# A change to a kernel

A Trainium2 kernel in raw Bass. Each change is traced through the code before it is run; then its result is given, and at the end why.

## The inputs

From the reference program:

~~~python
D_MODEL = 1024
BATCH = 1
SEQ = 2048
DEPTH = 1
ATTN_HEADS = 8
ATTN_KV_HEADS = 2
ATTN_HEAD_DIM = 64
ATTN_GROUP = ATTN_HEADS // ATTN_KV_HEADS
WINDOW = 128
ATTN_BLOCK = 128
ROT_DIM = ATTN_HEAD_DIM // 4
ROPE_THETA = 500000.0
ATTN_Q_WIDTH = ATTN_HEADS * ATTN_HEAD_DIM
ATTN_KV_WIDTH = ATTN_KV_HEADS * ATTN_HEAD_DIM
DN_HEADS = 4
DN_KEY_DIM = 128
DN_VAL_DIM = 128
DN_CONV = 4
DN_CHUNK = 64
DN_K_WIDTH = DN_HEADS * DN_KEY_DIM
DN_V_WIDTH = DN_HEADS * DN_VAL_DIM
DN_CONV_DIM = 2 * DN_K_WIDTH + DN_V_WIDTH
MIX_WIDTH = ATTN_Q_WIDTH + DN_V_WIDTH
FFN_HIDDEN = ((-(-8 * D_MODEL // 3) + 255) // 256) * 256
NORM_EPS = 1e-6
IN_SPLIT_SIZES = (ATTN_Q_WIDTH, ATTN_KV_WIDTH, ATTN_KV_WIDTH, DN_CONV_DIM,
                  DN_HEADS, DN_HEADS, DN_V_WIDTH, D_MODEL, D_MODEL)
IN_WIDTH = sum(IN_SPLIT_SIZES)
kernel_name = "hybrid_swa_sink_gdn_swiglu_adaln"
F32 = jnp.float32
_drawn_inputs = setup_inputs
def setup_inputs(seed: int = 0) -> dict:
    key = jax.random.key(seed)
    ks = jax.random.split(key, 24)
    D = D_MODEL
    def nrm(k, shape, fan_in):
        return jax.random.normal(k, shape, F32) * (fan_in ** -0.5)
    def gain(k, shape):
        return 1.0 + 0.02 * jax.random.normal(k, shape, F32)
    x = jax.random.normal(ks[0], (BATCH, SEQ, D), F32)
    c = jax.random.normal(ks[1], (BATCH, D), F32)
    offset = jax.random.randint(ks[2], (BATCH, 1), 0, 4096, dtype=jnp.int32)
    positions = offset + jnp.arange(SEQ, dtype=jnp.int32)[None, :]
    dt = jnp.exp(jax.random.uniform(ks[13], (DEPTH, DN_HEADS), F32,
                                    jnp.log(0.001), jnp.log(0.1)))
    return {
        "x": x,
        "c": c,
        "positions": positions,
        "ada_w": nrm(ks[3], (DEPTH, D, 6 * D), D),
        "ada_b": 0.01 * jax.random.normal(ks[4], (DEPTH, 6 * D), F32),
        "norm1_g": gain(ks[5], (DEPTH, D)),
        "w_in": nrm(ks[6], (DEPTH, D, IN_WIDTH), D),
        "conv_w": nrm(ks[7], (DEPTH, DN_CONV, 1, DN_CONV_DIM), DN_CONV),
        "q_norm_g": gain(ks[8], (DEPTH, ATTN_HEAD_DIM)),
        "k_norm_g": gain(ks[9], (DEPTH, ATTN_HEAD_DIM)),
        "sinks": 0.5 * jax.random.normal(ks[10], (DEPTH, ATTN_HEADS), F32),
        "a_log": jnp.log(jax.random.uniform(ks[11], (DEPTH, DN_HEADS), F32, 1.0, 16.0)),
        "dt_bias": dt + jnp.log(-jnp.expm1(-dt)),
        "dn_norm_g": gain(ks[12], (DEPTH, DN_VAL_DIM)),
        "w_branch": nrm(ks[14], (DEPTH, MIX_WIDTH, D), ATTN_Q_WIDTH),
        "w_out": nrm(ks[15], (DEPTH, D, D), D),
        "norm2_g": gain(ks[16], (DEPTH, D)),
        "w_gate_up": nrm(ks[17], (DEPTH, D, 2 * FFN_HIDDEN), D),
        "w_down": nrm(ks[18], (DEPTH, FFN_HIDDEN, D), FFN_HIDDEN),
    }
def setup_inputs(seed=0):
    import zlib
    import numpy as np
    out = dict(_drawn_inputs(seed))
    spreads = {}
    factors = {'ada_b': 3.852,
     'norm1_g': 6.297,
     'q_norm_g': 36.043,
     'k_norm_g': 33.046,
     'sinks': 200.0,
     'dn_norm_g': 22.564,
     'norm2_g': 15.323}
    for name, (base, spread) in spreads.items():
        noise = np.random.default_rng([zlib.crc32(name.encode()), seed]).standard_normal(out[name].shape)
        drawn = base * np.exp(spread * noise) if base else spread * noise
        out[name] = __import__('jax').numpy.asarray(drawn.astype(out[name].dtype))
    for name, factor in factors.items():
        out[name] = (out[name] * factor).astype(out[name].dtype)
    return out
~~~

## The kernel

This version passes the check below. Parts that the changes do not touch are left out, as marked.

~~~python
import concourse.bass as bass
from concourse import mybir
import numpy as np
P = 128
D = 1024
SEQ = 2048
HEADS, KV_HEADS, HEAD_DIM = 8, 2, 64
GROUP = HEADS // KV_HEADS
ROT = HEAD_DIM // 4
THETA = 500000.0
DN_HEADS, DN_DIM, TAPS = 4, 128, 4
FFN = 2816
EPS = 1e-6
KD = D // P
BLK = 512
# ... lines 16 to 18 left out
ATW = QKW + KV_HEADS * HEAD_DIM
# ... lines 20 to 35 left out
U_AT = U_DN + DNT
U_Z = U_AT + 2 * (ATW // 256)
U_GATE = U_Z + 4
U_BRANCH = U_GATE + 2 * KD
# ... lines 40 to 46 left out
J_AT = J_DN + DNT
J_Z = J_AT + 2 * 3
J_GATE = J_Z + 4
J_BRANCH = J_GATE + 2 * KD
# ... lines 51 to 69 left out
def sequence():
    units, banks = [], []
    for b in range(NB):
# ... lines 73 to 76 left out
        units += [(U_Z + h, "bank") for h in range(DN_HEADS)]
        units += [(U_GATE + i, "bank") for i in range(2 * KD)] + [(U_BRANCH + i, "two banks") for i in range(KD)]
# ... lines 79 to 82 left out
def emptied(b, j, who):
    return BANKS[:b * J_PER + j].count(who)
# ... lines 85 to 114 left out
N_GATE = len(GATE_ORDER)
DOWN_PRODUCTS = (1, 2, 6, 5, 7, 3, 4)
# ... lines 117 to 136 left out
def sum_tasks():
    first = (2, 3, 10, 11, 12, 13, 14, 5) + tuple(range(15, N_GATE))
    order = [(GATE_ORDER[n][0], {2: "c11", 3: "c12", 7: "c22", 4: "hid"}[GATE_ORDER[n][1]])
             for n in first if GATE_ORDER[n][1] in (2, 3, 7, 4)]
# ... lines 141 to 143 left out
    def __init__(self, sem, per, before=0):
        self.sem, self.per, self.before = sem, per, before
    def at(self, b, n):
        return b * self.per + (self.before + n)
def layer_program(nc, x, cond, pos, ada_w, ada_bc, g1, g2, qkg, sinks, a_log, dt_bias, conv_w,
# ... lines 149 to 164 left out
    h_hi, o = at("h_hi", [P, KD, BLK], fp32r, zone1)
    h_lo, top[0] = at("h_lo", [P, KD, BLK], fp32r, o)
# ... lines 167 to 369 left out
    def sig(name, per, before=0):
# ... lines 371 to 432 left out
    parked = [sig(f"parked{k}", 128) for k in range(2)]
# ... lines 434 to 488 left out
    with nc.Block() as block:
        @block.sync
        def _(sp):
# ... lines 492 to 575 left out
            for b in range(NB):
                for u in range(U_PER):
                    if u in (U_Z + 2, U_GATE, U_GATE + 2, U_GATE + 4):
                        park(b, (u - U_Z - 2) // 2)
                    if u == U_GATE + 4:
                        gather(b)
                    if u == U_GATE + 11:
                        write_images(b)
                    if u == U_GATE + 6:
# ... lines 585 to 588 left out
                    if u == U_GATE + 12:
# ... lines 590 to 675 left out
                def load_residual(k):
                    side, first = ((0, 0), (1, 0), (1, 4), (0, 4))[k]
                    part = slice(first, first + 4)
# ... lines 679 to 717 left out
        def _(pool):
# ... lines 719 to 733 left out
            def keep(ap, pattern, base, mult, op=ALU.is_ge):
                pool.affine_select(out=ap, in_=ap, compare_op=op, fill=0.0, base=base, pattern=pattern,
# ... lines 736 to 818 left out
        def _(act):
# ... lines 820 to 830 left out
            def split(b, u):
                s = slot(b, u)
                if b * U_PER + u >= NB * U_PER:
                    return
                act.wait_ge(w_loaded[s], 16 * ((b * U_PER + u) // RING + 1))
                unit_used(b, u - RING)
                if b == 2 and u < RING:
                    act.wait_ge(p_used.sem, p_used.at(0, (229, 231, 227)[u]))
                act.activation(w_hi[s][:, :], w_raw[s][:, :], ACT.Copy).then_inc(w_high.sem, 1)
# ... lines 840 to 847 left out
            def norm_high(which, k):
                mod, source = (1, xs[:, k, :]) if which in (2, 6) else (0, nf[:, k % 2, :])
                act.wait_ge(n_scaled.sem, n_scaled.at(which, k + 1))
                act.activation(h_hi[:, k, :], source, ACT.Identity, bias=mod_b[:, mod, k:k + 1]).then_inc(n_high.sem, 1)
# ... lines 852 to 924 left out
            def store_quarter(b, k):
                be = b // 2
                side, first, done = ((0, 0, 8), (1, 0, 24), (1, 4, 20), (0, 4, 28))[k]
                for c in range(2):
                    part = slice(first + 2 * c, first + 2 * c + 2)
# ... lines 930 to 952 left out
            split(0, 0)
            act.wait_ge(ada_read, 2)
            norm_high(N_OPEN, 0)
            split(0, 1)
# ... lines 957 to 970 left out
            for b in range(NB):
                split(b, 2)
                channel_out(b, 0)
                split(b, 3)
# ... lines 975 to 979 left out
                for c in range(DNT + 1):
# ... lines 981 to 985 left out
                    if 2 <= c < DNT:
                        split(b, c + 2)
# ... lines 988 to 1016 left out
                def z_out(h):
                    act.wait_ge(full.sem, full.at(b, J_Z + h + 1))
                    act.activation(z_act[:, h, :], bank(J_Z + h), ACT.Silu).then_inc(a_evac, 1)
# ... lines 1020 to 1023 left out
                    act.activation(t_sq[:, 0:4, :], m(0), ACT.Square)
                    act.activation(t_sq[:, 4:8, :], m(1), ACT.Square).then_inc(d_sq.sem, 1)
                    if t:
                        act.wait_ge(q_decayed.sem, q_decayed.at(b, t))
                    act.activation(t_E[:, :, :], m(3), ACT.Exp)
                    if t >= 2:
                        act.wait_ge(parked[t % 2].sem, parked[t % 2].at(b, 64))
                    for h in range(DN_HEADS):
                        last = act.activation(st_kd[t % 2][:, h, :], m(1)[:, h, :], ACT.Copy, scale=g_ed[:, t, h:h + 1])
                    last.then_inc(kd_ready.sem, 1)
                def key_decays(t):
                    act.wait_ge(masked.sem, masked.at(b, t + 1))
                    for h in range(DN_HEADS):
                        last = act.activation(t_dT[:, h, :], m(3)[:, h, :], ACT.Exp, bias=g_ngc[:, t, h:h + 1])
                    last.then_inc(decays.sem, 1)
                split(b, U_AT + 2)
                features(0)
                split(b, U_AT + 3)
                token_out(0)
                split(b, U_AT + 4)
                key_decays(0)
                features(1)
                split(b, U_AT + 5)
                token_out(1)
                split(b, U_Z)
                key_decays(1)
                features(2)
                split(b, U_Z + 1)
                token_out(2)
                split(b, U_Z + 2)
                act.drain()
                squares(0)
                key_decays(2)
                z_out(0)
                features(3)
                split(b, U_Z + 3)
                z_out(1)
# ... lines 1061 to 1068 stand in the diff
                    act.activation(kT[t % 2][:, :], m(1)[:, 0, :], ACT.Copy).then_inc(qT_ready.sem, 1)
                def own_scores(t, g):
                    act.wait_ge(scores.sem, scores.at(b, 2 * t + g + 1))
                    act.activation(by_parity(sc[:, 4 * g:4 * g + 4, 0:P]), halves(0), ACT.Copy).then_inc(own_copied.sem, 1)
                def exponentials(t, g):
                    act.wait_ge(maxed.sem, maxed.at(b, 2 * t + g + 1))
                    for h in range(4 * g, 4 * g + 4):
                        last = act.activation(sc[:, h, :], sc[:, h, :], ACT.Exp, bias=a_mx[:, h:h + 1],
                                              accum_out=a_sm[:, h:h + 1])
                    last.then_inc(exped.sem, 1)
                def normalise(t, g):
                    act.wait_ge(summed.sem, summed.at(b, 2 * t + g + 1))
                    for h in range(4 * g, 4 * g + 4):
                        last = act.activation(sc[:, h, 0:P], sc[:, h, 0:P], ACT.Copy, scale=a_sm[:, h:h + 1])
                    last.then_inc(probs_ready.sem, 1)
                def begin_inverse():
                    act.wait_ge(f_ready.sem, f_ready.at(b, NT))
                    flat = inv_c[:, :, :].rearrange("p r c -> p (r c)")
                    act.activation(inv_c[:, :, :], ones[0:NBASE * NC, 0:BASE].unsqueeze(1).to_broadcast([NBASE * NC, BASE, BASE]),
                                   ACT.Copy, scale=0.0)
                    act.drain()
                    act.activation(flat[:, 0:BASE * BASE:BASE + 1], ones[0:NBASE * NC, 0:BASE], ACT.Copy).then_inc(begun.sem, 1)
                def end_inverse():
                    act.wait_ge(inverted.sem, inverted.at(b, 1))
                    act.activation(nt_c[:, :, :], inv_c[:, :, :].rearrange("p r c -> p c r"), ACT.Copy
                                   ).then_inc(transposed.sem, 1)
                def attention_out(t):
                    act.wait_ge(attn_out.sem, attn_out.at(b, t + 1))
                    act.activation(oT[:, 0:4, t * P:t * P + P], m(0), ACT.Copy).then_inc(attn_saved.sem, 1)
                def gate_out(i):
                    act.wait_ge(full.sem, full.at(b, J_GATE + i + 1))
                    act.activation(gates[:, i, :], bank(J_GATE + i), ACT.Copy).then_inc(a_evac, 1)
                def keep_x(t):
                    act.wait_ge(x_prod.sem, x_prod.at(b, t + 1))
                    act.activation(block_of(lc_x, 1, 0, BASE), block_of(chain(t), 1, 0, BASE), ACT.Copy)
                    act.activation(block_of(lc_x, 3, 2, BASE), block_of(chain(t), 3, 2, BASE), ACT.Copy
                                   ).then_inc(x_ready.sem, 1)
                def keep_x2(t):
                    act.wait_ge(x2_prod.sem, x2_prod.at(b, t + 1))
                    act.activation(block_of(lc_x, 1, 0, 64), block_of(chain(t), 1, 0, 64), ACT.Copy).then_inc(x2_ready.sem, 1)
                def new_values(t):
                    act.wait_ge(z_prod.sem, z_prod.at(b, t + 1))
                    for h in range(DN_HEADS):
                        last = act.activation(lc_v[:, h, :], m(2)[:, h, :], ACT.Copy, scale=g_br[:, t, h:h + 1])
                    last.then_inc(v_ready.sem, 1)
                def out_squares(t):
                    act.wait_ge(kv_prod.sem, kv_prod.at(b, t + 1))
                    act.activation(lc_v[:, :, :], m(3), ACT.Square).then_inc(o_sq.sem, 1)
# ... lines 1117 to 1123 stand in the diff
                        begin_inverse()
# ... lines 1125 to 1144 stand in the diff
                    g, c = 4 + 2 * t, t - 2
                    split_gate(g)
                    keep_qk(t)
                    keep_x(c)
                    own_scores(t, 0)
                    gate_out(g)
                    keep_x2(c)
                    own_scores(t, 1)
                    for half in range(2):
                        exponentials(t, half)
                    normalise(t, 0)
                    new_values(c)
                    normalise(t, 1)
                    split_gate(g + 1)
                    out_squares(c)
                    gate_out(g + 1)
                    attention_out(t)
                split_gate(12)
                keep_x(2)
                keep_x2(2)
                gate_out(12)
                keep_x(3)
                new_values(2)
                split_gate(13)
                out_squares(2)
                keep_x2(3)
                act.activation(oA_hi[:, :, :], oT[:, 0:4, :], ACT.Copy).then_inc(oT_high.sem, 1)
                gate_out(13)
                split_gate(14)
                new_values(3)
                out_squares(3)
                gate_out(14)
                split_gate(15)
                gate_out(15)
                act.activation(v_prev[:, :], proj[:, NT - 1, QKW:ATW], ACT.Copy)
                act.wait_ge(dn_saved.sem, dn_saved.at(b, NT))
                act.activation(oD_hi[:, :, :], oT[:, 4:8, :], ACT.Copy).then_inc(oT_high.sem, 1)
                for i in range(KD + 1):
                    if i < KD:
                        split(b, U_BRANCH + i + 2)
# ... lines 1185 to 1193 left out
                split(b, U_OUT + 2)
                for i in range(8):
# ... lines 1196 to 1200 left out
                    if i < 5 or (b % 2 == 0 and i < 7):
                        split(b, U_OUT + i + 3)
# ... lines 1203 to 1270 left out
                if b < LAST:
                    split(b + 1, 0)
                    split(b + 1, 1)
                store_quarter(b, 3)
        @block.vector
        def _(dve):
# ... lines 1277 to 1304 left out
            def split(b, u):
                s = slot(b, u)
                if b * U_PER + u >= NB * U_PER:
                    return
                dve.wait_ge(w_high.sem, b * U_PER + (u + 1))
                dve.tensor_tensor(w_lo[s][:, :], w_raw[s][:, :], w_hi[s][:, :].bitcast(fp32), ALU.subtract
                                  ).then_inc(w_ready.sem, 1)
# ... lines 1312 to 1327 left out
            def norm_low(which, k):
                mod, source = (1, xs[:, k, :]) if which in (2, 6) else (0, nf[:, k % 2, :])
                dve.wait_ge(n_high.sem, n_high.at(rank_of(which), k + 1))
                dve.scalar_tensor_tensor(h_lo[:, k, :], source, mod_b[:, mod, k:k + 1], h_hi[:, k, :].bitcast(fp32),
# ... lines 1332 to 1378 left out
            split(0, 0)
            first_low(0)
            first_scale(1)
            split(0, 1)
# ... lines 1383 to 1479 left out
            def add_down(be, p):
                first = 4 * DOWN_PRODUCTS.index(p)
# ... lines 1482 to 1554 left out
            for b in range(NB):
# ... lines 1556 to 1597 left out
                split(b, 2)
# ... lines 1599 to 1602 left out
                for c in range(DNT):
                    if c >= 2:
                        split(b, c + 2)
                    elif c == 1:
                        split(b, 3)
# ... lines 1608 to 1641 left out
                    dve.drain()
                    dve.tensor_tensor(g_br[:, t, :], g_b[:, t, :], d_rk[:, :], ALU.mult)
                    dve.tensor_tensor(g_nbr[:, t, :], g_nb[:, t, :], d_rk[:, :], ALU.mult)
                    if t >= 2:
                        dve.wait_ge(parked[t % 2].sem, parked[t % 2].at(b, 64))
                    dve.wait_ge(d_root.sem, d_root.at(b, t + 1))
                    dve.tensor_tensor(st_vr[t % 2][:, :, :], m(2), over_heads(d_rt[:, :]), ALU.mult
                                      ).then_inc(vr_ready.sem, 1)
                def key_products(t):
                    dve.drain()
                    dve.wait_ge(gram.sem, gram.at(b, t + 1))
                    dve.wait_ge(decays.sem, decays.at(b, t + 1))
                    for h in range(DN_HEADS):
                        dve.scalar_tensor_tensor(st_nt[t % 2][:, h, :], m(0)[:, h, :], g_nbr[:, t, h:h + 1], t_dT[:, h, :],
                                                 ALU.mult, ALU.mult)
                    dve.tensor_tensor(st_at[t % 2][:, :, :], m(1), t_dT[:, :, :], ALU.mult).then_inc(f_ready.sem, 1)
                    q_cols = qkv[:, 0:4, HALO + t * P:HALO + t * P + P]
                    dve.tensor_tensor(q_cols, q_cols, t_E[:, :, :], ALU.mult).then_inc(q_decayed.sem, 1)
                dve.wait_ge(gc_high.sem, gc_high.at(b, 1))
                dve.tensor_tensor(gc_diag[32:GCK, :, :], gc_full[32:GCK, :, :], gc_diag[32:GCK, :, :].bitcast(fp32), ALU.subtract
                                  ).then_inc(gc_ready.sem, 1)
                split(b, U_AT + 2)
                dve.wait_ge(g_all.sem, g_all.at(b, 1))
                dve.tensor_scalar(g_negc[:, :, :], g_egc[:, :, :], -1.0, None, ALU.mult)
                if b < 2:
                    ada_sums(4 + 4 * b)
                key_norms(0)
                for t in range(NT):
                    split(b, U_AT + 2 * t + 3)
                    split(b, U_AT + 2 * t + 4)
                    key_products(t)
                    if b < 2:
                        modulation(4 + 4 * b + t)
                    if t < NT - 1:
                        if b < 2:
                            ada_sums(5 + 4 * b + t)
# ... lines 1678 to 1684 stand in the diff
                def max_scores(t, g):
                    wait_alone(dve, own_copied, own_copied.at(b, 2 * t + g + 1))
                    older = halves(1)
                    if t == 0 and b == 0:
                        if g:
                            dve.drain()
                        dve.tensor_scalar(by_parity(prev_sc[:, :, :]), older, neg_first[:, 0:1], None, ALU.add)
                        dve.drain()
                        older = by_parity(prev_sc[:, :, :])
                    dve.copy_predicated(out=by_parity(sc[:, 4 * g:4 * g + 4, 0:P]),
                                        mask=m_prev[:, :].unsqueeze(1).unsqueeze(1).to_broadcast([P, 2, 2, P]),
                                        data=older)
                    dve.drain()
                    dve.tensor_reduce(a_mx[:, 4 * g:4 * g + 4], sc[:, 4 * g:4 * g + 4, :], AX.X, ALU.max)
                    dve.drain()
                    dve.tensor_scalar(a_mx[:, 4 * g:4 * g + 4], a_mx[:, 4 * g:4 * g + 4], -1.0, None, ALU.mult
                                      ).then_inc(maxed.sem, 1)
                def split_probs(t, g):
                    dve.wait_ge(probs_turned.sem, probs_turned.at(b, 2 * t + g + 1))
                    dve.tensor_tensor(pT[g][0][:, :, :], m(g), each_head(tri[:, :]), ALU.mult)
                    dve.tensor_tensor(pT[g][1][:, :, :], m(g), each_head(gtm[:, :]), ALU.mult).then_inc(probsT_ready.sem, 1)
                def sweep(c):
                    n, w = BASE - 1 - c, c + 1
                    step = tmp_c[:, 0:n * w].rearrange("p (r c) -> p r c", c=w)
                    dve.drain()
                    dve.tensor_tensor(step, nt_c[:, c, c + 1:BASE].unsqueeze(2).to_broadcast([NBASE * NC, n, w]),
                                      inv_c[:, c:c + 1, 0:w].to_broadcast([NBASE * NC, n, w]), ALU.mult)
                    dve.drain()
                    return dve.tensor_tensor(inv_c[:, c + 1:BASE, 0:w], inv_c[:, c + 1:BASE, 0:w], step, ALU.add)
                def sweeps(first, count):
                    for c in range(first, first + count):
                        last = sweep(c)
                    if first + count == BASE - 1:
                        last.then_inc(inverted.sem, 1)
                def merge_t(t):
                    dve.wait_ge(y_prod.sem, y_prod.at(b, t + 1))
                    for kept, r, c in ((lc_t, 1, 0), (lc_u, 2, 3), (lc_u, 0, 1)):
                        last = dve.tensor_copy(block_of(kept[t % 2], r, c, BASE), block_of(chain(t), r, c, BASE))
                    last.then_inc(t_merged.sem, 1)
                def residual(t):
                    dve.wait_ge(ks_prod.sem, ks_prod.at(b, t + 1))
                    dve.wait_ge(vr_loaded.sem, vr_loaded.at(b, 16 * (t + 1)))
                    for h in range(DN_HEADS):
                        last = dve.scalar_tensor_tensor(lc_r[:, h, :], m(2)[:, h, :], g_negc[:, t, h:h + 1], lc_r[:, h, :],
                                                        ALU.mult, ALU.add)
                    last.then_inc(r_ready.sem, 1)
                def merge_u(t):
                    dve.wait_ge(up_prod.sem, up_prod.at(b, t + 1))
                    dve.tensor_copy(block_of(lc_u[t % 2], 0, 1, 64), block_of(chain(t), 0, 1, 64)).then_inc(u_merged.sem, 1)
                def update_state(t):
                    dve.wait_ge(kv_prod.sem, kv_prod.at(b, t + 1))
                    for h in range(DN_HEADS):
                        last = dve.scalar_tensor_tensor(state[:, h, :], state[:, h, :], g_dl[:, t, h:h + 1], m(2)[:, h, :],
                                                        ALU.mult, ALU.add)
                    last.then_inc(s_ready.sem, 1)
                def out_mean(t):
                    dve.wait_ge(o_sq.sem, o_sq.at(b, t + 1))
                    dve.tensor_reduce(o_ss[:, :], lc_v[:, :, :], AX.X, ALU.add)
                    dve.drain()
                    dve.scalar_tensor_tensor(o_ss[:, :], o_ss[:, :], 1.0 / DN_DIM, g_qe[:, t, :], ALU.mult, ALU.add
                                             ).then_inc(o_ssq.sem, 1)
                def out_gated(t):
                    dve.wait_ge(o_rstd.sem, o_rstd.at(b, t + 1))
                    dve.tensor_tensor(t_o[:, :, :], m(3), over_heads(o_rs[:, :]), ALU.mult).then_inc(o_ready.sem, 1)
                def delta_out(t):
                    dve.wait_ge(o_turned.sem, o_turned.at(b, t + 1))
                    dve.scalar_tensor_tensor(oT[:, 4:8, t * P:t * P + P], m(3), dng[:, 0:1], z_act[:, :, t * P:t * P + P],
                                             ALU.mult, ALU.mult).then_inc(dn_saved.sem, 1)
                def split_gate(g):
# ... lines 1754 to 1762 stand in the diff
                        split_gate(g)
                    if t == 0:
                        dve.wait_ge(begun.sem, begun.at(b, 1))
                        dve.wait_ge(gathered.sem, gathered.at(b, 16 * NBASE))
                    sweeps(first, n0)
                    if t == 0:
                        split_gate(g + 1)
                    max_scores(t, 1)
                    if t:
                        split_gate(g + 1)
                    prepare(b, t + 1, 0)
                    sweeps(first + n0, n1)
                    if t:
                        split_gate(g + 2)
                        sweeps(first + n0 + n1, n2)
                    for half in range(2):
                        split_probs(t, half)
                    if t == 0:
                        split_gate(g + 2)
                    for step in range(1, 5):
                        prepare(b, t + 1, step)
                    split_gate(g + 3)
                    if t == 0:
                        sweeps(first + n0 + n1, n2)
                    first += n0 + n1 + n2
                for t in (2, 3):
                    g, c = 4 + 2 * t, t - 2
                    split_gate(g)
                    sink_column()
                    if t < NT - 1:
                        prepare(b, t + 1, 0)
                        dve.wait_ge(qk_turned.sem, qk_turned.at(b, t + 1))
                        for step in range(1, 5):
                            prepare(b, t + 1, step)
                    merge_t(c)
                    residual(c)
# ... lines 1799 to 1807 left out
                    split_gate(g + 1)
                    update_state(c)
                    out_mean(c)
                split_gate(12)
# ... lines 1812 to 1817 left out
                split_gate(13)
# ... lines 1819 to 1826 left out
                split_gate(14)
# ... lines 1828 to 1830 left out
                split_gate(15)
# ... lines 1832 to 1837 left out
                for i in range(KD + 1):
                    if i < KD:
                        split(b, U_BRANCH + i + 2)
# ... lines 1841 to 1862 left out
                split(b, U_OUT + 2)
                dve.wait_ge(x1_loaded.sem, x1_loaded.at(b, 16))
                for i in range(KD):
# ... lines 1866 to 1876 left out
                    if i < 5 or (b % 2 == 0 and i < 7):
                        split(b, U_OUT + i + 3)
# ... lines 1879 to 1968 left out
                if b < LAST:
                    split(b + 1, 0)
                for k in range(seen, N_STEPS):
                    after_step(b, k)
                if b < LAST:
                    split(b + 1, 1)
        @block.tensor
        def _(pe):
# ... lines 1977 to 2017 left out
            def keep_warm(j, count):
                for _ in range(count):
# ... lines 2020 to 2044 left out
            def by_feature(b, u, j, hi, lo, kk=range(KD), first=0, count=None):
                s, n = slot(b, u), 3 * len(kk)
                count = n if count is None else count
                if first == 0:
                    pe.wait_ge(w_ready.sem, w_ready.at(b, u + 1))
                    free_bank(b, j)
                for i in range(first, first + count):
                    k, part = kk[i // 3], i % 3
                    w = (w_lo if part == 2 else w_hi)[s][:, k * P:k * P + P]
                    r = (lo if part == 1 else hi)[:, k, :]
                    last = pe.matmul(bank(j), w, r, start=(i == 0), stop=(i == n - 1))
                return last
# ... lines 2057 to 2065 left out
            def by_token(b, u, j, half, hi, lo, kn=4, between=None):
# ... lines 2067 to 2071 left out
                for t in range(NT):
                    if t == 2 and between is not None:
                        between()
                    for k in range(kn):
                        for part in range(3):
                            l = (lo if part == 1 else hi)[:, half * kn + k, t * P:t * P + P]
                            w = (w_lo if part == 2 else w_hi)[s][:, k * 256:k * 256 + 256]
                            first = half == 0 and k == 0 and part == 0 and t % 2 == 0
                            final = half == 1 and k == kn - 1 and part == 2
                            last = pe.matmul(pair(j)[:, t, :], l, w, start=first, stop=final, skip_group_check=True)
# ... lines 2082 to 2087 left out
            def product(out, k, tile, hi, lo, c, first, last):
                for part in range(3):
                    w = (fw_lo if part == 2 else fw_hi)[k][:, c * P:c * P + P]
                    done = pe.matmul(out, w, (lo if part == 1 else hi)[:, tile, :] if tile is not None else (lo if part == 1 else hi),
                                     start=(first and part == 0), stop=(last and part == 2), skip_group_check=True)
# ... lines 2093 to 2109 left out
            def gate_product(b, n, k):
# ... lines 2111 to 2118 left out
                hi, lo, first = {1: (h_hi, h_lo, 0), 2: (h_hi, h_lo, 4), 3: (b22_hi, b22_lo, 0), 4: (t4_hi, t4_lo, 0),
                                 5: (t1_hi, t1_lo, 0), 6: (t2_hi, t2_lo, 0), 7: (t3_hi, t3_lo, 0)}[p]
                done = product(bank_of(i, p), part_slot(b, n), first + k, hi, lo, k, k == 0 and p in (1, 2, 5), k == 3)
# ... lines 2122 to 2130 left out
            for b in range(NB):
                def feature_pair(u, j, hi, lo, kk, ready, steps=1):
                    for k in kk:
                        ready(k)
                        for s in range(2):
                            last = by_feature(b, u + s, j + s * steps, hi, lo, kk, first=3 * k, count=3)
                            if k == kk[-1]:
                                last.then_inc(full.sem, 1 if s else steps)
                def feature_unit(u, j, hi, lo, steps=1):
                    by_feature(b, u, j, hi, lo).then_inc(full.sem, steps)
                if b == 0:
                    for k in range(KD):
# ... lines 2143 to 2151 left out
                        for c in range(2):
                            last = by_feature(b, U_DN + c, c, h_hi, h_lo, first=3 * k, count=3)
                            if k == KD - 1:
                                last.then_inc(full.sem, 1)
                else:
                    ready = rank_of((N_OPEN, 1, N_DOWN, 5)[b])
                    pe.wait_ge(n_ready.sem, n_ready.at(ready, 4))
                    by_feature(b, U_DN, 0, h_hi, h_lo, count=12)
                    pe.wait_ge(n_ready.sem, n_ready.at(ready, KD))
                    by_feature(b, U_DN, 0, h_hi, h_lo, first=12, count=12).then_inc(full.sem, 1)
                    by_feature(b, U_DN + 1, 1, h_hi, h_lo).then_inc(full.sem, 1)
                by_group(b, J_BOTH, h_hi, h_lo).then_inc(full.sem, 2)
                for c in range(2, DNT):
                    feature_unit(U_DN + c, j_dn(c), h_hi, h_lo)
# ... lines 2166 to 2177 left out
                def token_half(u, j, half, between=None):
                    last = by_token(b, u + half, j, half, h_hi, h_lo, between=between)
# ... lines 2180 to 2193 left out
                        if b < 2:
                            pe.wait_ge(ada_read, 4 + 4 * b + t)
                    pe.matmul(m(3), rows_of[:, t, :], gc_diag[:, :, :], start=True, stop=True, skip_group_check=True)
                    for i in range(3):
                        if t == 0 and i == 2:
                            pe.wait_ge(silu_done.sem, silu_done.at(b, DNT))
                        for h in range(4):
                            last = pe.transpose(m(i)[:, h, :], dn_cols(4 * i + h, t), ident[:, :])
                    last.then_inc(tok_turned.sem, 1)
                def key_grams(t):
                    pe.wait_ge(kd_ready.sem, kd_ready.at(b, t + 1))
                    pe.matmul(m(3), ident_r[:, :], each_head(above[:, :]), start=False, stop=True, skip_group_check=True
                              ).then_inc(masked.sem, 1)
                    for h in range(4):
                        pe.matmul(m(0)[:, h, :], dn_cols(4 + h, t), dn_cols(4 + h, t), start=True, stop=True)
                    for h in range(4):
                        last = pe.matmul(m(1)[:, h, :], dn_cols(4 + h, t), dn_cols(h, t), start=True, stop=True)
                    last.then_inc(gram.sem, 1)
                def modulation_product(t):
                    if b < 2:
                        pe.wait_ge(vr_ready.sem, vr_ready.at(b, t + 1))
                        ada_product(4 + 4 * b + t)
                def z_unit(h):
                    feature_unit(U_Z + h, J_Z + h, h_hi, h_lo)
                token_half(U_AT, J_AT, 0)
                for t in range(NT):
                    u, j = U_AT + 2 * t, J_AT + 2 * t
                    turn_features(t)
                    if t < 3:
                        token_half(u, j, 1)
                    else:
                        z_unit(1)
                    key_grams(t)
                    if t:
                        modulation_product(t)
                    if t < 2:
# ... lines 2230 to 2243 stand in the diff
                        count -= n
                def turn_attention(t):
                    if t:
                        pe.wait_ge(attn_saved.sem, attn_saved.at(b, t))
                    else:
                        pe.wait_ge(f_ready.sem, f_ready.at(b, NT))
                    turn_qk(b, t)
                def score(t, g):
                    if g:
                        pe.wait_ge(maxed.sem, maxed.at(b, 2 * t + 1))
                    else:
                        pe.wait_ge(qT_ready.sem, qT_ready.at(b, t + 1))
                    for old, keys in enumerate((kT[t % 2], kT[(t + 1) % 2])):
                        for a in range(2):
                            for parity in range(2):
                                rows = slice(64 * parity, 64 * parity + 64)
                                last = pe.matmul(m(parity)[:, 2 * old + a, :], qT[rows, 2 * g + a, :], keys[rows, :],
                                                 start=True, stop=True)
                    last.then_inc(scores.sem, 1)
                def turn_probs(t):
                    pe.wait_ge(maxed.sem, maxed.at(b, 2 * t + 2))
                    for g in range(2):
                        pe.wait_ge(probs_ready.sem, probs_ready.at(b, 2 * t + g + 1))
                        for h in range(4):
                            last = pe.transpose(m(g)[:, h, :], sc[:, 4 * g + h, 0:P], ident[:, :])
                        last.then_inc(probs_turned.sem, 1)
                def attend(t):
                    for g in range(2):
                        pe.wait_ge(probsT_ready.sem, probsT_ready.at(b, 2 * t + g + 1))
                        for part, tile in enumerate((t, t - 1)):
                            for kv in range(KV_HEADS):
                                v = (proj[:, tile, QKW + 64 * kv:QKW + 64 * kv + 64] if tile >= 0
                                     else v_prev[:, 64 * kv:64 * kv + 64])
                                o_ap = m(0)[64 * kv:64 * kv + 64, 2 * g:2 * g + 2, :]
                                last = pe.matmul(o_ap, v, pT[g][part][:, kv::2, :], start=(part == 0), stop=(part == 1))
                    last.then_inc(attn_out.sem, 1)
# ... lines 2280 to 2313 left out
                def level_x2(t):
                    pe.wait_ge(t_merged.sem, t_merged.at(b, t + 1))
                    if t < 2:
                        pe.wait_ge(r_ready.sem, r_ready.at(b, t + 1))
                    each(block_of(chain(t), 1, 0, 64), lambda h: block_of(lc_nt[t % 2], 0, 1, 64)[:, h, :],
                         lambda h: block_of(lc_t[t % 2], 0, 0, 64)[:, h, :], x2_prod)
                def level_u(t):
                    pe.wait_ge(x2_ready.sem, x2_ready.at(b, t + 1))
                    each(block_of(chain(t), 0, 1, 64), lambda h: block_of(lc_x, 1, 0, 64)[:, h, :],
                         lambda h: block_of(lc_u[t % 2], 1, 1, 64)[:, h, :], up_prod)
                def solve(t):
                    pe.wait_ge(u_merged.sem, u_merged.at(b, t + 1))
                    pe.wait_ge(r_ready.sem, r_ready.at(b, t + 1))
                    each(m(2), lambda h: lc_u[t % 2][:, h, :], lambda h: lc_r[:, h, :], z_prod)
                def delta_products(t):
                    pe.wait_ge(v_ready.sem, v_ready.at(b, t + 1))
                    pe.wait_ge(ak_loaded.sem, ak_loaded.at(b, 32 * (t + 1)))
                    if t:
                        pe.wait_ge(dn_saved.sem, dn_saved.at(b, t))
                    for h in range(DN_HEADS):
                        pe.matmul(m(3)[:, h, :], dn_cols(h, t), state[:, h, :], start=True, stop=False)
                        pe.matmul(m(3)[:, h, :], lc_at[:, h, :], lc_v[:, h, :], start=False, stop=True)
                    each(m(2), lambda h: lc_kd[:, h, :], lambda h: lc_v[:, h, :], kv_prod)
                def turn_delta(t):
                    pe.wait_ge(o_ready.sem, o_ready.at(b, t + 1))
                    for h in range(DN_HEADS):
                        last = pe.transpose(m(3)[:, h, :], t_o[:, h, :], ident[:, :])
                    last.then_inc(o_turned.sem, 1)
                for t in range(2):
                    fill(12 if t == 0 else 6)
                    turn_attention(t)
                    fill(8)
                    score(t, 0)
                    fill(20)
                    score(t, 1)
                    fill(32)
# ... lines 2350 to 2356 stand in the diff
                    level_x(c)
                    fill(4)
                    level_y(c)
                    score(t, 0)
                    fill(6 if c == 0 else 0)
                    keys_state(c)
                    fill(4 if c == 0 else 10)
                    level_x2(c)
                    score(t, 1)
                    fill(6)
                    level_u(c)
                    if c:
                        turn_delta(c - 1)
                    fill(5)
                    solve(c)
                    fill(10)
                    turn_probs(t)
                    delta_products(c)
                    fill(2)
                    attend(t)
                    fill(5)
                level_x(2)
                fill(4)
                level_y(2)
                keys_state(2)
                fill(7)
                level_x2(2)
                fill(6)
                level_u(2)
                turn_delta(1)
                fill(5)
                level_x(3)
                solve(2)
                fill(4)
                level_y(3)
                fill(6)
                delta_products(2)
                level_x2(3)
                fill(7)
                level_u(3)
                fill(5)
                keys_state(3)
                fill(8)
                solve(3)
# ... lines 2401 to 2407 stand in the diff
                    if side == 0:
                        pe.wait_ge(w_ready.sem, w_ready.at(b, u + 1))
                    if i == 0:
                        pe.wait_ge(oT_ready.sem, oT_ready.at(b, side + 1))
                    free_bank(b, j)
                    s = slot(b, u)
                    for k in range(4):
                        for part in range(3):
                            kk = 4 * side + k
                            w = (w_lo if part == 2 else w_hi)[s][:, kk * P:kk * P + P]
                            side_hi, side_lo = ((oA_hi, oA_lo), (oD_hi, oD_lo))[side]
                            r = (side_lo if part == 1 else side_hi)[:, k, :]
                            last = pe.matmul(bank(j), w, r, start=(k == 0 and part == 0), stop=(k == 3 and part == 2))
                    if side:
                        last.then_inc(full.sem, 2)
                branch(0, 0)
                branch(1, 0)
                branch(0, 1)
                branch(1, 1)
                for i in range(2, KD):
                    branch(i, 0)
                    branch(i, 1)
                def merged_ready(k):
                    pe.wait_ge(mg_ready.sem, mg_ready.at(b, k + 1))
                feature_pair(U_OUT, J_OUT, mg_hi, mg_lo, range(KD), merged_ready)
                norm_stat(N_NEXT[b])
                for i in range(2, KD):
                    if i == 3:
                        norm_spread(N_NEXT[b])
                    feature_unit(U_OUT + i, J_OUT + i, mg_hi, mg_lo)
                if b % 2 == 0:
                    continue
                be = b // 2
                pe.wait_ge(n_ready.sem, n_ready.at(rank_of(N_NEXT[b]), 4))
                for n in range(6):
                    if n == 2:
# ... lines 2444 to 2544 left out
~~~

## The check

Each version is built for the chip and then run in the instruction-level simulator with its race detector on. The run must end, and the outputs must be finite and agree with the reference within bounds. A version can fail by a data race, a semaphore race, a deadlock, NaN or inf, wrong values, a read of memory that it has not written, or a refusal by the build. The simulator fills memory that was never written with NaN and refuses most reads of bytes that still belong to an earlier tile.

## Change 1, to the kernel above

~~~diff
--- before.py
+++ after.py
@@ -1061,8 +1061,6 @@
                 split(b, U_GATE)
                 key_decays(3)
                 z_out(2)
-                split(b, U_GATE + 1)
-                z_out(3)
                 def keep_qk(t):
                     act.wait_ge(qk_turned.sem, qk_turned.at(b, t + 1))
                     act.activation(qT[:, :, :], m(0), ACT.Copy)
@@ -1117,7 +1115,9 @@
                 def split_gate(g):
                     split(b, U_GATE + g + 2)
                 for t in range(2):
-                    g = 4 * t
+                    g = 4 * t - (t == 0)
+                    if t:
+                        split_gate(3)
                     split_gate(g)
                     keep_qk(t)
                     if t == 0:
@@ -1125,20 +1125,22 @@
                     own_scores(t, 0)
                     split_gate(g + 1)
                     exponentials(t, 0)
+                    if t == 0:
+                        z_out(3)
                     own_scores(t, 1)
                     normalise(t, 0)
-                    gate_out(g)
+                    gate_out(4 * t)
                     squares(t + 1)
                     exponentials(t, 1)
                     normalise(t, 1)
                     split_gate(g + 2)
-                    gate_out(g + 1)
+                    gate_out(4 * t + 1)
                     if t == 1:
                         end_inverse()
                     split_gate(g + 3)
-                    gate_out(g + 2)
+                    gate_out(4 * t + 2)
                     attention_out(t)
-                    gate_out(g + 3)
+                    gate_out(4 * t + 3)
                 act.wait_ge(at_ssq.sem, at_ssq.at(b, 3))
                 squares(3)
                 for t in (2, 3):
@@ -1678,7 +1680,6 @@
                         key_norms(t + 1)
                 for step in range(5):
                     prepare(b, 0, step)
-                split(b, U_GATE + 1)
                 def sink_column():
                     dve.drain()
                     dve.tensor_copy(sc[:, :, P:P + 1], snk[:, :].unsqueeze(2))
@@ -1754,9 +1755,8 @@
                     split(b, U_GATE + g + 2)
                 first = 0
                 for t, (n0, n1, n2) in enumerate(((4, 5, 8), (4, 6, 4))):
-                    g = 4 * t
-                    if t == 0:
-                        split_gate(g)
+                    g = 4 * t - (t == 0)
+                    split_gate(3 if t else g)
                     sink_column()
                     max_scores(t, 0)
                     if t:
@@ -2230,14 +2230,13 @@
                         token_half(u + 2, j + 2, 0, (lambda: modulation_product(0)) if t == 0 else None)
                     else:
                         z_unit(2 * t - 4)
-                z_unit(3)
                 left = [0]
                 def fill(count):
-                    count = min(count, 16 * 24 - left[0])
+                    count = min(count, 17 * 24 - left[0])
                     while count:
                         i, at_ = divmod(left[0], 24)
                         n = min(count, 24 - at_)
-                        last = by_feature(b, U_GATE + i, J_GATE + i, h_hi, h_lo, first=at_, count=n)
+                        last = by_feature(b, U_Z + 3 + i, J_Z + 3 + i, h_hi, h_lo, first=at_, count=n)
                         if at_ + n == 24:
                             last.then_inc(full.sem, 1)
                         left[0] += n
@@ -2350,7 +2349,7 @@
                     turn_probs(t)
                     fill(22 if t == 0 else 30)
                     attend(t)
-                    fill(111 * (t + 1) - left[0])
+                    fill(123 * (t + 1) - left[0])
                 for t in (2, 3):
                     c = t - 2
                     turn_attention(t)
@@ -2401,7 +2400,7 @@
                 turn_delta(2)
                 fill(12)
                 delta_products(3)
-                fill(16 * 24)
+                fill(17 * 24)
                 turn_delta(3)
                 def branch(i, side):
                     u, j = U_BRANCH + i, J_BRANCH + 2 * i + side
~~~

### Trace

1. The hunks in order.
 - ACT, before `keep_qk`: drops `split(b, U_GATE + 1)` and `z_out(3)`.
 - ACT, `for t in range(2)`: `g` becomes -1 for t=0 and stays 4 for t=1; `split_gate(3)` is added at the head of t=1; `z_out(3)` goes between `exponentials(0, 0)` and `own_scores(0, 1)`; the `gate_out` indices become `4 * t + k`.
 - DVE, after `prepare(b, 0, step)`: drops `split(b, U_GATE + 1)`.
 - DVE loop: the same `g`, with `split_gate(3 if t else g)` at the head.
 - PE: drops `z_unit(3)`; `fill` covers 17 units starting at `U_Z + 3`, `J_Z + 3`.
 - PE: the level after each attention tile becomes 123 * (t+1); the closing fill becomes 17*24.
 Semaphores touched: w_high, w_ready, full, a_evac. Buffers touched: weight slots, z_act, the rotating banks.

2. Is each unit split exactly once and in order on ACT? `split_gate(g)` is `split(b, U_GATE + g + 2)`. U_GATE is split before `key_decays(3)`. At t=0, g=-1 gives -1, 0, 1, 2, which are U_GATE+1..+4. At t=1, `split_gate(3)` gives +5, then 4..7 give +6..+9. t=2 goes on with `split_gate(8)`, +10. There is no gap and no duplicate, so w_high counts match.

3. The same on DVE. ATW = 640+128 = 768, so U_Z = U_AT+6 and U_GATE = U_AT+10. The key loop at t=3 splits U_AT+9 = U_Z+3 and U_AT+10 = U_GATE. At t=0, the head gives +1, `split_gate(g + 1)` +2, `split_gate(g + 2)` +3, `split_gate(g + 3)` +4. At t=1, the head gives +5, `if t: split_gate(g)` +6, then +7, +8, +9. `w_high` is awaited at `b * U_PER + (u + 1)`, so the counts agree.

4. PE range. i runs 0..16: i=0 is U_Z+3 and J_Z+3; i=1 is U_GATE, because U_GATE = U_Z+4 and J_GATE = J_Z+4; i=16 is U_GATE+15. `full` rises by one per finished unit in the old order. On ACT, a_evac still rises z0, z1, z2, z3, gate 0, so the counts behind `emptied` name the same banks. All 24 products of each unit are issued with start only at i==0.

5. Can t=0 lock up? The ring is taken as 3 slots, from the three-entry tuple in ACT `split`. The bodies of `unit_used`, `free_bank` and the SP load are left out; reuse of a slot is taken as needing unit u-3, and reuse of a bank as needing j-4.
 PE: `fill(12)` runs half of z3 and needs w_ready of U_Z+3, which DVE issues before `key_products(3)`. `turn_attention(0)` waits for f_ready at NT, and ACT reaches `key_decays(3)` with nothing depending on z3: its split of U_GATE needs U_Z+1. `fill(8)` makes 20. `score(0, 0)` needs `keep_qk(0)`. Ahead of that stands the split of U_GATE+1, which needs U_Z+2 used, and `z_unit(2)` was issued in the preceding PE loop.

6. Then `fill(20)` makes 40: z3 ends at 24, followed by 16 products of gate 0, whose weights are ready. ACT `own_scores(0, 0)` is followed by the split of U_GATE+2, which needs z3 used. That comes after `score(0, 0)` on PE and waits for nothing further from ACT. `exponentials(0, 0)` needs maxed 1; DVE gives it after the split of U_GATE+1 and own_copied 1. `z_out(3)` waits for z3, already complete at 24. `score(0, 1)` needs maxed 1 only.

7. DVE waits for `gathered` before its first sweeps, and now has split only through U_GATE+1, one unit less than before. Does the gather depend on the missing one? SP calls `gather(b)` at u == U_GATE+4, after issuing U_GATE+3. That slot needs U_GATE released, which DVE has done. If the load waited for PE use of U_GATE instead, `fill(32)` completes it at 48, after `score(0, 1)`, with w_ready for U_GATE+1 already given. Neither reading closes a cycle. f_ready 4 and `begun` also precede.

8. `fill(32)` makes 72: gates 0 and 1 complete. `gate_out(0)` and the split of U_GATE+3 are met at 48, `gate_out(1)` at 72. `turn_probs(0)` needs `normalise(0, 1)`, which stands ahead of that split. `fill(22)` makes 94 inside gate 2; its w_ready comes from DVE before `max_scores(0, 1)`. After `attend(0)`, `fill(123 - 94)` is 29: gate 2 ends at 96, gate 3 at 120, and gate 4 gets 3 products. Gate 3 needs U_GATE+3, which DVE splits after `split_probs`, and the bank of z3, emptied long before. Gate 4 needs U_GATE+4, which ACT splits ahead of `gate_out(2)` and DVE after the prepare steps, and gate 0's bank. `gate_out(2)` and `gate_out(3)` are met at 96 and 120.

9. t=1: ACT's head splits +5 and +6, needing gates 2 and 3 used (96 and 120), both before `keep_qk(1)`. PE: 6+8 makes 137, inside gate 4. `fill(20)` makes 157: gate 4 ends at 144, and gate 5 needs U_GATE+5, split at DVE's head. The split of +7 needs gate 4, met in the same fill after `score(1, 0)`. `fill(32)` makes 189: gate 5 ends at 168, and gate 6 needs +6, split after `max_scores(1, 0)`. `gate_out(5)` and the split of +8 are met. `fill(30)` makes 219: gate 6 at 192, gate 7 at 216, and 3 products of gate 8, which need +8; DVE splits that before `split_probs`, and ACT before `end_inverse`. Hence `attend(1)` is not starved. `end_inverse` needs the last sweeps, which follow only that split.

10. Last fill of t=1: 246-219 = 27, so gate 8 ends at 240 and 6 products of gate 9 are issued. The old version stood at 222 = 9*24+6, the same point. Tiles 2 and 3 add 42 each and the tail 52, then 12, so 394 is reached and `fill(17 * 24)` issues the final 14 to 408. From here the order equals the old one.

11. Data order for moved accesses. z_act rows of head 3 are written later, but `delta_out` reads them much later, on DVE, which has by then passed own_copied 2, raised by an ACT instruction behind `z_out(3)`. ACT is strict FIFO according to the Trainium skill's PSUM page. Is FIFO order alone completion? That page does not say so outright; but `z_out(3)` also raises a_evac, which PE awaits in `free_bank` for gate 3's bank (taken as j-4), before the `full` and later signals that reach `delta_out`. The bank of z3 is read by ACT after `full` and rewritten after a_evac. h_hi and h_lo keep their last reader at the closing fill.

12. Neighbours: `z_out(3)` touches neither sc nor a_sm. On DVE, `sink_column` and `sweep` each open with `dve.drain()`, so the moved splits remove no separation. m(0) and m(1) are still protected at `turn_attention(0)` by f_ready at NT; the removed `z_unit(3)` carried only waits that `fill(12)` now carries for the same unit.

13. Weighing: no count, bank or slot disagrees, and no wait cycle was found. The riskiest new access is ACT's split of U_GATE+2, which overwrites U_Z+3's slot while z3 is half done. It is closed by `unit_used(b, u - RING)`, met inside `fill(20)` after `score(0, 0)`. Residual doubt lies in the left-out SP waits at U_GATE+6 and in `free_bank`. The forecast is a pass.

Verdict before the run: it passes the check (chance of passing: 90 in 100).

### Result

The version passed the check. It also gave the right result on a Trainium2 chip.

## Why change 1 passed

A near version deadlocked:

~~~text
DeadlockException: Deadlock detected!
simulate(): machine quiescent with 57 timeline(s) still parked — deadlock:
  core 0 I-14474: parked on SemWait { wait: SyncWait { sync_type: semaphore, id: 145, ant_name: Some("qT_ready"), wait_mode: sem_ge_imm, wait_value: Some(1), wait_reg: None }, receive_overhead_ns: 29 }
  core 0 I-1940: parked on SemWait { wait: SyncWait { sync_type: semaphore, id: 149, ant_name: Some("exped"), wait_mode: sem_ge_imm, wait_value: Some(1), wait_reg: None }, receive_overhead_ns: 35 }
[cut]
~~~

From that version to this one (the hunks that bear on the fault; 5 others are left out):

~~~diff
--- before.py
+++ after.py
@@ -1062,5 +1062,4 @@
                 key_decays(3)
                 z_out(2)
-                split(b, U_GATE + 1)
                 def keep_qk(t):
                     act.wait_ge(qk_turned.sem, qk_turned.at(b, t + 1))
@@ -1117,5 +1116,7 @@
                     split(b, U_GATE + g + 2)
                 for t in range(2):
-                    g = 4 * t
+                    g = 4 * t - (t == 0)
+                    if t:
+                        split_gate(3)
                     split_gate(g)
                     keep_qk(t)
~~~

The tight spot is weight-slot reuse around `z3`. With a ring of three, ACT's split of `U_GATE + 2` must wait in `unit_used(b, u - RING)` until PE finishes `U_Z + 3`. PE now issues only 12 + 8 = 20 of its 24 products before `score(0, 0)`, which waits for `qT_ready`, raised by `keep_qk(0)`.

In the near version ACT ran `split(b, U_GATE + 1)` early. With `g = 4 * t`, `split_gate(g)` at t=0 was then the split of `U_GATE + 2`, ahead of `keep_qk(0)`. ACT waited for the last 4 products, and PE waited for `qT_ready` before issuing them. That matches the parked wait on `qT_ready` for value 1. The wait on `exped` for 1 is likely downstream.

Here `g = 4 * t - (t == 0)` makes that first split `U_GATE + 1`, which needs only `U_Z + 2`, already issued by `z_unit(2)`. The split of `U_GATE + 2` follows `own_scores(0, 0)`, and `fill(20)` completes `z3`.

The rule comes from the code: a slot wait ahead of a signal must not need PE work queued behind the wait for that signal. The ring size is inferred from the three-entry tuple `(229, 231, 227)`.

The trace in hindsight. The forecast was right. Steps 5 and 6 decided it: 20 products before `score(0, 0)`, the split of `U_GATE + 1` needing `U_Z + 2`, and `U_GATE + 2` needing `z3`. Step 13 says the slot is overwritten "while z3 is half done"; false: 20 of 24 products are issued before `score(0, 0)`, and the wait holds for all 24. The other counts recompute: 40, 72, 94, 123, 246, 394, 408. Steps 5, 8 and 11 rest on guesses about left-out bodies (ring of three, banks at j-4), and step 7 on unseen SP waits. The pass settles that those waits close no cycle in the simulator. The chip gave the right result as well.

To carry over. When part of a matrix product is deferred behind a PE wait, list every weight-slot reuse that needs the product complete, and check that none stands on ACT ahead of the signal for which PE waits.
